# A change to a kernel

A Trainium2 kernel in Tile. Each change is traced through the code before it is run; then its result is given, and at the end why.

## The inputs

From the reference program:

~~~python
D_MODEL = 1024
BATCH = 1
SEQ = 256
DEPTH = 1
N_HEADS = 8
HEAD_DIM = 64
ATTN_WIDTH = N_HEADS * HEAD_DIM
MOBA_BLOCK = 256
MOBA_TOPK = 3
Q_CHUNK = 64
ROPE_THETA = 500000.0
ROT_DIM = HEAD_DIM // 4
CONV_GROUPS = 8
CONV_WIDTH = 512
CONV_K = 3
D_FF = 2816
FFN_CONV_K = 3
GATE_WIDTH = 2 * D_MODEL
IN_WIDTH = 3 * ATTN_WIDTH + 3 * CONV_WIDTH + GATE_WIDTH
DEEPNORM_ALPHA = (2.0 * DEPTH) ** 0.25
DEEPNORM_BETA = (8.0 * DEPTH) ** -0.25
LN_EPS = 1e-5
kernel_name = "hybrid_moba_shortconv_convffn_deepnorm"
_drawn_inputs = setup_inputs
def setup_inputs(seed: int = 0) -> dict:
    key = jax.random.key(seed)
    ks = jax.random.split(key, 16)
    f32 = jnp.float32
    nrm = lambda k, shape, s: jax.random.normal(k, shape, f32) * s
    return {
        "x": jax.random.normal(ks[0], (BATCH, SEQ, D_MODEL), f32),
        "positions": jnp.broadcast_to(jnp.arange(SEQ, dtype=jnp.int32), (BATCH, SEQ)),
        "w_in": nrm(ks[1], (DEPTH, D_MODEL, IN_WIDTH), D_MODEL ** -0.5),
        "b_gate": nrm(ks[2], (DEPTH, GATE_WIDTH), 0.1),
        "w_attn_out": nrm(ks[3], (DEPTH, ATTN_WIDTH, D_MODEL), ATTN_WIDTH ** -0.5),
        "conv_w_mix": nrm(ks[4], (DEPTH, CONV_K, CONV_WIDTH), CONV_K ** -0.5),
        "w_conv_out": nrm(ks[5], (DEPTH, CONV_WIDTH, D_MODEL), CONV_WIDTH ** -0.5),
        "w_o": nrm(ks[6], (DEPTH, D_MODEL, D_MODEL), DEEPNORM_BETA * D_MODEL ** -0.5),
        "ln1_g": 1.0 + nrm(ks[7], (DEPTH, D_MODEL), 0.02),
        "ln1_b": nrm(ks[8], (DEPTH, D_MODEL), 0.02),
        "w_up": nrm(ks[9], (DEPTH, D_MODEL, 2 * D_FF), D_MODEL ** -0.5),
        "conv_w_ffn": nrm(ks[10], (DEPTH, FFN_CONV_K, 2 * D_FF), FFN_CONV_K ** -0.5),
        "w_down": nrm(ks[11], (DEPTH, D_FF, D_MODEL), DEEPNORM_BETA * D_FF ** -0.5),
        "ln2_g": 1.0 + nrm(ks[12], (DEPTH, D_MODEL), 0.02),
        "ln2_b": nrm(ks[13], (DEPTH, D_MODEL), 0.02),
    }
def setup_inputs(seed=0):
    import zlib
    import numpy as np
    out = dict(_drawn_inputs(seed))
    spreads = {}
    factors = {'b_gate': 5.188, 'ln1_g': 2.749, 'ln1_b': 2.867, 'ln2_g': 2.891, 'ln2_b': 2.747}
    for name, (base, spread) in spreads.items():
        noise = np.random.default_rng([zlib.crc32(name.encode()), seed]).standard_normal(out[name].shape)
        drawn = base * np.exp(spread * noise) if base else spread * noise
        out[name] = __import__('jax').numpy.asarray(drawn.astype(out[name].dtype))
    for name, factor in factors.items():
        out[name] = (out[name] * factor).astype(out[name].dtype)
    return out
~~~

## The kernel

This version passes the check below. Parts that the changes do not touch are left out, as marked.

~~~python
import math
from contextlib import ExitStack
import concourse.bass as bass
import concourse.tile as tile
from concourse import mybir
from concourse._compat import with_exitstack
F32 = mybir.dt.float32
F32R = mybir.dt.float32r
BF16 = mybir.dt.bfloat16
I32 = mybir.dt.int32
U16 = mybir.dt.uint16
AF = mybir.ActivationFunctionType
ALU = mybir.AluOpType
P = 128
S = 256
D = 1024
KT = D // P
H = 8
HD = 64
AW = 512
CW = 512
DFF = 2816
NP = DFF // P
ALPHA = 2.0 ** 0.25
EPS = 1e-5
SCALE = 1.0 / math.sqrt(HD)
NEG = -1e30
INV_FREQ = [1.0, 0.1939227432012558, 0.03760603070259094, 0.007292664609849453,
            0.0014142135623842478, 0.00027424818836152554, 5.318295734468848e-05,
            1.0313385246263351e-05]
TWO_PI = 6.283185307179586
PI_LO = 3.1415925
MAGIC = 12582912.0
def two_pi_parts(n, bits):
    parts, rest = [], TWO_PI
    for _ in range(n):
        e = math.floor(math.log2(rest))
        q = 2.0 ** (e - bits + 1)
        c = math.floor(rest / q) * q
        parts.append(c)
        rest -= c
    parts.append(rest)
    return parts
CHUNK = 2048
PIECES = {0: (0, 512, 768, 1280, 1792), 1: (0, 768, 1792), **{c: (0, 1024, 2048) for c in range(36, 41)}}
OFF_B, OFF_C, OFF_H, OFF_G = 3 * AW, 3 * AW + CW, 3 * AW + 2 * CW, 3 * AW + 3 * CW
TAIL = 8
LAST = 4
DOWNS = {3: 2, 4: 1, 5: 2, 6: 2, 7: 1, 8: 2, 9: 2, 10: 2}
def ffn_order():
    out, d = [], 0
    for c in range(NP // 2):
        out.extend(("up", c, v) for v in range(4))
        for _ in range(DOWNS.get(c, 0)):
            out.append(("dn", d, 0))
            d += 1
    out.extend(("dn", i, 0) for i in range(d, NP))
    assert d == NP - TAIL
    return out
def plan():
    chunks, units, first = [], [], {}
    def chunk(*us):
        c, off = len(chunks), 0
        chunks.append([])
        for k, n, blocks in us:
            chunks[c].append(len(units))
            units.append((c, off, k, n, blocks))
            off += k * n
        assert off <= CHUNK
    def mark(name):
        first[name] = len(units)
    def rows(w, k):
        chunk(*[(1, D, [(w, k + u, k + u + 1, 0, D)]) for u in range(2)])
    mark("qkv")
    for k in range(KT):
        chunk((1, S, [("xT", k, k + 1, 0, S)]),
              (2, 512, [("w_in", k, k + 1, 0, 1024)]),
              (1, 512, [("w_in", k, k + 1, 1024, 1536)]))
    for off in (OFF_H, OFF_C, OFF_B):
        mark(off)
        for half in range(2):
            chunk(*[(2, 512, [("w_in", k, k + 1, off, off + 512) for k in (4 * half + 2 * u, 4 * half + 2 * u + 1)])
                    for u in range(2)])
    for nb in range(4):
        mark(("g", nb))
        for half in range(2):
            chunk(*[(2, 512, [("w_in", k, k + 1, OFF_G + nb * 512, OFF_G + nb * 512 + 512)
                              for k in (4 * half + 2 * u, 4 * half + 2 * u + 1)]) for u in range(2)])
    for nh in range(2):
        for nm in ("co", "ao"):
            mark((nm, nh))
            chunk(*[(2, 512, [(nm, k, k + 1, nh * 512, nh * 512 + 512) for k in (2 * u, 2 * u + 1)]) for u in range(2)])
    mark("wo")
    for k in range(0, 8, 2):
        rows("w_o", k)
    order = ffn_order()
    for o in range(0, len(order), 2):
        us = []
        for e, (kind, c, v) in enumerate(order[o:o + 2]):
            if kind == "up":
                first.setdefault(("up", c), len(units) + e)
                us.append((2, 512, [("w_up", k, k + 1, a + (2 * c + i) * P, a + (2 * c + i + 1) * P)
                                    for k in (2 * v, 2 * v + 1) for i in range(2) for a in (0, DFF)]))
            else:
                first["dn", c] = len(units) + e
                us.append((1, D, [("w_dn", c, c + 1, 0, D)]))
        chunk(*us)
    return chunks, units, first
def transfers(chunks, units):
    out, at = [], 0
    for c, us in enumerate(chunks):
        end = units[us[-1]][1] + units[us[-1]][2] * units[us[-1]][3]
        cuts = PIECES.get(c, (0, end))
        assert cuts[-1] == end
        out.append([])
        for a, b in zip(cuts, cuts[1:]):
            out[c].append((a, b, at))
            at += P * (b - a)
    return out
@with_exitstack
def layer_kernel(ctx: ExitStack, tc: tile.TileContext, x, wpack, cpack, b_gate, ln1_g, ln1_b, ln2_g, ln2_b, out):
    nc = tc.nc
    cst = ctx.enter_context(tc.tile_pool(name="cst", bufs=1))
    big = ctx.enter_context(tc.tile_pool(name="big", bufs=1))
    wp = ctx.enter_context(tc.tile_pool(name="wp", bufs=1))
    tmp = ctx.enter_context(tc.tile_pool(name="tmp", bufs=1))
    psum = ctx.enter_context(tc.tile_pool(name="psum", bufs=4, space=bass.MemoryType.PSUM))
    single = ExitStack()
    ps_pool = single.enter_context(tc.tile_pool(name="qk", bufs=2, space=bass.MemoryType.PSUM))
    ctx.enter_context(tc.manual_schedule())
    def acc_bank(name):
        return psum.tile([P, 512], F32, tag="acc", name=name)
    def ps_bank(name):
        return ps_pool.tile([P, 512], F32, tag="ps", name=name)
    def scratch(shape, name, bufs=None, tag="scr"):
        return tmp.tile(shape, F32, tag=tag, name=name, bufs=bufs or 5)
    halves = None
    xr = None
    RAW_BUFS, HL_BUFS = 4, 11
    RAW_HOMES = {4: "d8", 5: "e8", 6: "rows", 7: "x"}
    EARLY = RAW_BUFS + len(RAW_HOMES)
    chunks, plan_units, U = plan()
    blocks = transfers(chunks, plan_units)
    units = [dict(chunk=c, off=off, shape=(k, n), h=None, l=None) for c, off, k, n, _ in plan_units]
    raws = []
    hold = []
    def issue_dma(c):
        c = min([c] + hold)
        while len(raws) <= c and len(raws) < len(chunks):
            i = len(raws)
            if i in RAW_HOMES:
                t = big.tile([P, CHUNK], F32, tag=RAW_HOMES[i], name=f"raw{i}")
            else:
                t = wp.tile([P, CHUNK], F32, tag="raw", name=f"raw{i}", bufs=RAW_BUFS)
            raws.append(t)
            for j, (a, b, off) in enumerate(blocks[i]):
                queue = nc.scalar if i == 0 and j % 2 else nc.sync
                queue.dma_start(t[:, a:b], wpack[off:off + P * (b - a)].rearrange("(p n) -> p n", p=P))
    def issue_ready():
        while len(raws) < len(chunks) and all(units[u]["l"] is not None for u in chunks[len(raws) - RAW_BUFS]):
            n = len(raws)
            issue_dma(n)
            if len(raws) == n:
                return
    def load_xr():
        nonlocal xr
        xr = big.tile([P, 2, D], F32, tag="x", name="xr")
        nc.sync.dma_start(xr, x[0].rearrange("(t p) d -> p t d", p=P))
    LAST_UNITS = [U["dn", i] for i in range(NP - LAST, NP)]
    negmean = cst.tile([P, LAST], F32, name="negmean")
    unread = []
    def alloc(u, part, tag):
        k, n = units[u]["shape"]
        units[u][part] = wp.tile([P, k, n], F32R, tag=tag, name=f"{tag}{u}", bufs=HL_BUFS)
    def split_start(u):
        issue_dma(units[u]["chunk"] + RAW_BUFS - 1)
        alloc(u, "h", "wh")
        alloc(u, "l", "wl")
        return units[u]["h"], units[u]["l"]
    def split_h(u):
        issue_dma(units[u]["chunk"] + RAW_BUFS - 1)
        alloc(u, "h", "wh")
        if u in LAST_UNITS:
            j = LAST_UNITS.index(u)
            if j == 0:
                unread.append(big.tile([P, D], F32, tag="x", name="unread"))
            nc.scalar.activation(unread[0], raw_of(u)[:, 0], AF.Copy, scale=-1.0 / D, accum_out=negmean[:, j:j + 1])
            nc.scalar.activation(units[u]["h"], raw_of(u), AF.Identity, bias=negmean[:, j:j + 1])
        else:
            nc.scalar.activation(units[u]["h"], raw_of(u), AF.Copy)
    def split_l(u):
        alloc(u, "l", "wl")
        if u in LAST_UNITS:
            j = LAST_UNITS.index(u)
            nc.vector.scalar_tensor_tensor(units[u]["l"], raw_of(u), negmean[:, j:j + 1], units[u]["h"].bitcast(F32),
                                           op0=ALU.add, op1=ALU.subtract)
        else:
            nc.vector.tensor_tensor(units[u]["l"], raw_of(u), units[u]["h"].bitcast(F32), op=ALU.subtract)
    def raw_of(u):
        un = units[u]
        k, n = un["shape"]
        return raws[un["chunk"]][:, un["off"]:un["off"] + k * n].rearrange("p (k n) -> p k n", k=k)
    def split_part(u, k0, k1, eng=None):
        un = units[u]
        hl_split(un["h"][:, k0:k1], un["l"][:, k0:k1], raw_of(u)[:, k0:k1], eng)
    def split(u, eng=None):
        if u < len(units) and units[u]["h"] is None:
            split_start(u)
            split_part(u, 0, units[u]["shape"][0], eng)
        elif u < len(units) and units[u]["l"] is None:
            split_l(u)
    def low(l, src, h):
        nc.vector.tensor_tensor(l, src, h.bitcast(F32), op=ALU.subtract)
    def hl_split(h, l, src, eng=None):
        nc.scalar.activation(h, src, AF.Copy)
        (eng or nc.vector).tensor_tensor(l, src, h.bitcast(F32), op=ALU.subtract)
    issue_dma(1)
    warm = acc_bank("warm")
    def warm_up(n):
        some = nc.const_aps.tensor(1.0, (P, P), BF16)
        for i in range(n):
            nc.tensor.matmul(warm[:, 0:P], some, some, start=True, stop=True)
    warm_up(31)
    mask = scratch([P, 512], "mask", tag="fc", bufs=2)
    for c in range(3):
        nc.gpsimd.memset(mask[:, c * P:(c + 1) * P], 0.0)
    nc.gpsimd.affine_select(out=mask[:, 256:384], in_=mask[:, 256:384], compare_op=ALU.is_ge, fill=NEG, base=0,
                            pattern=[[-1, P]], channel_multiplier=1)
    nc.gpsimd.affine_select(out=mask[:, 0:128], in_=mask[:, 0:128], compare_op=ALU.is_ge, fill=NEG, base=0,
                            pattern=[[-1, P]], channel_multiplier=1)
    MASK = [mask[:, 0:128], mask[:, 128:384]]
    PCOL = [slice(0, 128), slice(128, 384)]
    neghalf = cst.tile([P, 1], F32, name="neghalf")
    nc.gpsimd.memset(neghalf, -0.5)
    neghalf2 = cst.tile([P, 1], F32, name="neghalf2")
    ones32 = cst.tile([P, 2], F32, name="ones32")
    nc.gpsimd.memset(ones32, 1.0)
    ones = cst.tile([P, 2], F32R, name="ones")
    invf = cst.tile([P, 8], F32, name="invf")
    for i, f in enumerate(INV_FREQ):
        nc.gpsimd.memset(invf[:, i:i + 1], f)
    consts = cst.tile([P, 146 + 2 * KT], F32, name="consts")
    nc.sync.dma_start(consts, cpack)
    posi = consts[:, 144:146].bitcast(I32)
    LN1G, LN1B = (consts[:, 146 + i * KT:146 + (i + 1) * KT] for i in range(2))
    xT = big.tile([P, KT, 2, S], F32R, tag="xT", name="xT")
    xh, xl = xT[:, :, 0], xT[:, :, 1]
    def w_ffn(tap, j):
        return consts[:, tap * 44 + j:tap * 44 + j + 1]
    def w_mix(tap, j):
        return consts[:, 132 + tap * 4 + j:133 + tap * 4 + j]
    cs = cst.tile([P, 2, 2, 8], F32, name="cs")
    RT = {}
    def rope_tables(part):
        if part == 2:
            nc.scalar.activation(cs, RT["r"], AF.Sin)
            return
        parts = two_pi_parts(6, 4)
        if part == 1:
            n, r = RT["n"], RT["r"]
            for c in parts[1:]:
                nc.vector.scalar_tensor_tensor(r, n, -c, r, op0=ALU.mult, op1=ALU.add)
            nc.vector.tensor_scalar(r[:, 0], r[:, 0], math.pi / 2, None, op0=ALU.add)
            nc.vector.tensor_scalar(r, r, PI_LO, -PI_LO, op0=ALU.min, op1=ALU.max)
            return
        temps = scratch([P, 88], "rope_temps", tag="z", bufs=1)
        posf = temps[:, 0:2]
        nc.vector.tensor_copy(posf, posi)
        ang = temps[:, 2:18].rearrange("p (t i) -> p t i", t=2)
        nc.vector.tensor_tensor(ang, posf[:, :, None].to_broadcast([P, 2, 8]),
                                invf[:, None, :].to_broadcast([P, 2, 8]), op=ALU.mult)
        n = RT["n"] = temps[:, 18:50].rearrange("p (f t i) -> p f t i", f=2, t=2)
        r = RT["r"] = temps[:, 50:82].rearrange("p (f t i) -> p f t i", f=2, t=2)
        for f, ph in ((0, 0.25), (1, 0.0)):
            nc.vector.tensor_scalar(n[:, f], ang, 1.0 / TWO_PI, ph, op0=ALU.mult, op1=ALU.add)
        nc.vector.tensor_scalar(n, n, MAGIC, MAGIC, op0=ALU.add, op1=ALU.subtract)
        for f in range(2):
            nc.vector.scalar_tensor_tensor(r[:, f], n[:, f], -parts[0], ang, op0=ALU.mult, op1=ALU.add)
    def mm3(o, ah, al, bh, bl, start, stop):
        nc.tensor.matmul(o, ah, bh, start=start, stop=False)
        nc.tensor.matmul(o, ah, bl, start=False, stop=False)
        nc.tensor.matmul(o, al, bh, start=False, stop=stop)
    def unit_rows(u, k0, banks, ah, al, first, last, ts=(0, 1)):
        un = units[u]
        nk = un["shape"][0]
        for t in ts:
            for k in range(nk):
                mm3(banks[t], ah[:, k0 + k, t * P:(t + 1) * P], al[:, k0 + k, t * P:(t + 1) * P],
                    un["h"][:, k, :], un["l"][:, k, :], first and k == 0, last and k == nk - 1)
    LA = 4
    MIXW = (0, 0, 0, 0)
    MIXS = (10, 10, 8, 11)
    YH = (5, 6, 7, 8, 8, 9, 10, 10, 11, 11, 12, 13, 13, 14, 14, 15, 16, 17, 17, 18, 18, 18, 18, 18)
    YL = (4, 5, 6, 7, 8, 8, 9, 10, 10, 11, 11, 11, 12, 13, 13, 14, 14, 16, 17, 17, 18, 18, 18, 18)
    QK = [ps_pool.tile([P, 2, AW], F32, tag="qk", name=f"qk{t}") for t in range(2)]
    qkH = qkHT = None
    qkT = big.tile([P, 2, 2, KT, P], F32R, tag="b16", name="qkT")
    vpt = big.tile([P, 3584], F32R, tag="c16", name="vpt")
    vp = vpt[:, 0:2048].rearrange("p (t g n) -> p t g n", t=2, g=4)
    PT = vpt[:, 2048:3584].rearrange("p (a j n) -> p a j n", a=2, j=2)
    aT = yT = None
    def qk_plain(t, m):
        nonlocal qkH
        if qkH is None:
            qkH = big.tile([P, 2, 2, 2 * AW], U16, tag="rows", name="qkH")
        src = QK[t][:, m].bitcast(U16).rearrange("p (h d w) -> p w h d", d=HD, w=2)
        dst = qkH[:, t].rearrange("p w (m h d) -> p w m h d", m=2, d=HD)
        nc.scalar.activation(dst[:, :, m, :, 16:HD], src[:, :, :, 16:HD], AF.Copy)
    def rope(t):
        xv = QK[t].rearrange("p a (h d) -> p (a h) d", d=HD)[:, :, 0:16].rearrange("p h (i f) -> p h i f", i=2)
        a = scratch([P, 16, 2, 8], f"ra{t}")
        b = scratch([P, 16, 2, 8], f"rb{t}")
        co = cs[:, 0, t][:, None, None, :].to_broadcast([P, 16, 2, 8])
        si = cs[:, 1, t][:, None, None, :].to_broadcast([P, 16, 2, 8])
        nc.vector.tensor_tensor(a, xv, co, op=ALU.mult)
        nc.vector.tensor_tensor(b, xv, si, op=ALU.mult)
        nc.vector.tensor_tensor(a[:, :, 0, :], a[:, :, 0, :], b[:, :, 1, :], op=ALU.subtract)
        nc.vector.tensor_tensor(a[:, :, 1, :], a[:, :, 1, :], b[:, :, 0, :], op=ALU.add)
        dst = qkH[:, t].rearrange("p w (h d) -> p w h d", d=HD)[:, :, :, 0:16]
        nc.vector.tensor_copy(dst, a.rearrange("p h i f -> p (h i f)").bitcast(U16).rearrange("p (h d w) -> p w h d", d=16, w=2))
    def qk_transpose(t):
        nonlocal qkHT
        if qkHT is None:
            qkHT = big.tile([P, 2, 16, P], U16, tag="x", name="qkHT")
        nc.sync.dma_start_transpose(qkHT[:, t], qkH[:, t].rearrange("p w n -> p (w n)"))
    QW = {}
    def qk_words(e, t):
        w = QW[e, t] = scratch([P, 2, S], f"qw{e}{t}", tag="pr", bufs=2)
        src = qkHT[:, t].rearrange("p (w m g) q -> p w m (g q)", w=2, m=2)[:, :, :, e * 256:(e + 1) * 256]
        dst = w.rearrange("p m n -> p (m n)").bitcast(U16)
        if STEPS["qwE"][2 * e + t]:
            nc.vector.tensor_copy(dst.rearrange("p (m n w) -> p w m n", m=2, w=2), src)
        else:
            nc.scalar.activation(dst.rearrange("p (m n w) -> p m n w", m=2, w=2), src.rearrange("p w m n -> p m n w"), AF.Copy)
    def qk_part(a, e, t):
        return qkT[:, a, t].rearrange("p (m g) q -> p m (g q)", m=2)[:, :, e * 256:(e + 1) * 256]
    def qk_h(e, t):
        nc.scalar.activation(qk_part(0, e, t), QW[e, t], AF.Copy)
    def qk_l(e, t):
        low(qk_part(1, e, t), QW[e, t], qk_part(0, e, t))
    SB, SM, PR = {}, {}, {}
# ... lines 342 to 354 left out
    def masked(p):
        st = tmp.tile([P, 16], F32, tag="st", name=f"st{p}", bufs=4)
        if p == 2:
            SM["late"] = big.tile([P, 2, 2, 384], F32, tag="rows", name="sm23")
# ... lines 359 to 362 left out
        for t in (1, 0):
            for j in range(2):
                nc.vector.tensor_tensor_reduce(
                    out=sm[:, j, PCOL[t]], in0=SB[p][j][:, t * 256:t * 256 + P * (t + 1)],
                    in1=lows[:, j] if t == 0 else MASK[t], scale=SCALE,
                    scalar=-3.0e38, op0=ALU.add, op1=ALU.max, accum_out=st[:, 2 * t + j:2 * t + j + 1])
        nc.vector.tensor_scalar(st[:, 4:8], st[:, 0:4], -1.0, None, op0=ALU.mult)
        SM[p] = (sm, st)
    def exps(p):
        sm, st = SM[p]
        for t in range(2):
            for j in range(2):
                i = 2 * t + j
                nc.scalar.activation(sm[:, j, PCOL[t]], sm[:, j, PCOL[t]], AF.Exp, bias=st[:, 4 + i:5 + i],
                                     accum_out=st[:, 8 + i:9 + i])
        PR[p] = (sm, st)
    def normalize(p):
        pr, st = PR[p]
        nc.vector.reciprocal(st[:, 12:16], st[:, 8:12])
        for t in range(2):
            for j in range(2):
                i = 2 * t + j
                nc.vector.tensor_scalar(pr[:, j, PCOL[t]], pr[:, j, PCOL[t]], st[:, 12 + i:13 + i], None, op0=ALU.mult)
    def words(p):
        return PR[p][0].rearrange("p j n -> p (j n)").bitcast(U16).rearrange("p (n h) -> p h n", h=2)
    def probs_halves(p):
        nonlocal halves
        if p == 0:
            halves = big.tile([P, 2, 1536], U16, tag="x", name="halves")
        nc.vector.tensor_copy(halves[:, 0].rearrange("p (h n) -> p h n", h=2), words(p))
    def probs_T(p):
        nc.sync.dma_start_transpose(halves[:, 1].rearrange("p (m q) -> p m q", q=P), halves[:, 0])
    def probs_words(p):
        src = halves[:, 1].rearrange("p (h n) -> p h n", h=2)
        if STEPS["wE"][p]:
            nc.vector.tensor_copy(words(p), src)
        else:
            nc.scalar.activation(words(p).rearrange("p h n -> p n h"), src.rearrange("p h n -> p n h"), AF.Copy)
    def probs_h(p):
        nc.scalar.activation(PT[:, 0], PR[p][0], AF.Copy)
    def probs_l(p):
        low(PT[:, 1], PR[p][0], PT[:, 0])
    def attend(p):
        o = PR[p, "o"] = [ps_bank(f"av{p}_{j}").rearrange("p (a s) -> p a s", a=2) for j in range(2)]
        for j in range(2):
            js = slice(j * P, (j + 1) * P)
            nc.tensor.matmul(o[j], vp[:, 0, p, js], PT[:, :, j, 0:256], start=True, stop=False)
            nc.tensor.matmul(o[j][:, :, P:S], vp[:, 1, p, js], PT[:, :, j, 256:384], start=False, stop=True)
    def attend_out(p):
        PR[p, "c"] = [scratch([P, 2, S], f"ac{p}_{j}") for j in range(2)]
        for j in range(2):
            nc.scalar.activation(PR[p, "c"][j][0:HD], PR[p, "o"][j][HD:P], AF.Copy)
    def attend_sum(p):
        c, o = PR[p, "c"], PR[p, "o"]
        for j in range(2):
            nc.vector.tensor_tensor(c[0][j * HD:(j + 1) * HD], o[j][0:HD], c[j][0:HD], op=ALU.add)
        nc.vector.tensor_tensor(c[0][:, 0], c[0][:, 0], c[0][:, 1], op=ALU.add)
    def attend_h(p):
        nonlocal aT
        if aT is None:
            aT = big.tile([P, 4, 2, S], F32R, tag="d8", name="aT")
        nc.scalar.activation(aT[:, p, 0, :], PR[p, "c"][0][:, 0], AF.Copy)
    def attend_l(p):
        low(aT[:, p, 1, :], PR[p, "c"][0][:, 0], aT[:, p, 0, :])
    beside = {}
    def at(u, part, f, *a):
        beside.setdefault(u, {}).setdefault(part, []).append((f, a))
    def at_once(u, part, f, *a):
        beside.setdefault(u, {}).setdefault(part, []).insert(0, (f, a))
    done = {"h": 0, "l": 0}
    SPLIT_LAST = U[("up", 0)] + 2
    def slot(u, products=None):
# ... lines 435 to 440 left out
        while done["h"] <= min(u + ahead[0], SPLIT_LAST):
            if units[done["h"]]["h"] is None:
                split_h(done["h"])
            done["h"] += 1
        for f, a in mine.get("act2", []) + mine.get("first", []):
            f(*a)
        while done["l"] <= min(u + ahead[1], SPLIT_LAST):
# ... lines 448 to 452 left out
    def v_parts(t):
        o = vp[:, t].rearrange("p g (a d) -> p g a d", d=HD)
        return o[:, :, 0:4:2], o[:, :, 1:4:2], banks[2][t].rearrange("p (g j d) -> p g j d", g=4, j=2)
    def evac_v():
        for t in range(2):
            h, _, b = v_parts(t)
            nc.scalar.activation(h, b, AF.Copy)
    def v_low(t):
        h, l, b = v_parts(t)
        low(l, b, h)
    def open_ps():
        nonlocal ps_pool
        single.close()
        ps_pool = single.enter_context(tc.tile_pool(name="ps", bufs=4, space=bass.MemoryType.PSUM))
    C0 = U[OFF_H]
    EARLY_SPLITS = C0 + 6
    STEPS = dict(vl=[3, 0],
# ... lines 470 to 503 left out
    AHEAD = list(zip(STEPS["lah"], STEPS["lal"]))
    def on(engine, step, f, *a):
        u, part = divmod(step, 2)
        at(C0 + u, (("act", "act2"), ("first", "dve"))[engine][part], f, *a)
    for t in range(2):
        at(C0, "first", rope, t)
        at(C0, "first", qk_transpose, t)
    for t in range(2):
        on(1, STEPS["vl"][t], v_low, t)
    at(C0 + 2, "first", open_ps)
    for i in range(4):
        on(STEPS["qwE"][i], STEPS["qw"][i], qk_words, i // 2, i % 2)
# ... lines 516 to 533 left out
    def x_split(k):
        issue_dma(max(k + RAW_BUFS - 1, min(k, RAW_BUFS) + EARLY - 1))
        if k == 1:
            nc.vector.tensor_copy(xh[:, k, :], raws[k][:, 0:S])
            low(xl[:, k, :], raws[k][:, 0:S], xh[:, k, :])
        else:
            hl_split(xh[:, k, :], xl[:, k, :], raws[k][:, 0:S])
    def qkv_split(k):
        if k < KT:
            x_split(k)
            u = U["qkv"] + 3 * k + 1
            if k < 3:
                split_start(u)
                split_part(u, 0, 1)
                split_part(u, 1, 2)
            split(u)
            split(u + 1)
    def qkv_weights(k, m):
        ua, ub = (units[U["qkv"] + 3 * k + 1 + e] for e in range(2))
        return (ub["h"][:, 0, :], ub["l"][:, 0, :]) if m == 2 else (ua["h"][:, m, :], ua["l"][:, m, :])
    banks = [[QK[t][:, m] for t in range(2)] for m in range(2)] + [[acc_bank(f"v{t}") for t in range(2)]]
    def qkv_passes(k, m, ts, ps):
        wh, wl = qkv_weights(k, m)
        for t in ts:
            for p in ps:
                nc.tensor.matmul(banks[m][t], (xl if p == 2 else xh)[:, k, t * P:(t + 1) * P], wl if p == 1 else wh,
                                 start=k == 0 and p == 0, stop=k == KT - 1 and p == 2)
    def low_last(k, m):
        for p in (0, 2, 1):
            qkv_passes(k, m, (0, 1), (p,))
    w0, wh0, wl0 = (a[:, 0] for a in (raw_of(1), *split_start(1)))
    def first_q(c, ps):
        cc = slice(c * 256, c * 256 + 256)
        for p in ps:
            for t in range(2):
                nc.tensor.matmul(banks[0][t][:, cc], (xl if p == 2 else xh)[:, 0, t * P:(t + 1) * P],
                                 (wl0 if p == 1 else wh0)[:, cc], start=c == 0 and p == 0, stop=False)
# ... lines 571 to 579 left out
    for c in range(2):
        cc = slice(c * 256, c * 256 + 256)
        low(wl0[:, cc], w0[:, cc], wh0[:, cc])
        first_q(c, (1,))
    w1, h1, l1 = (a[:, 1] for a in (raw_of(1), units[1]["h"], units[1]["l"]))
    nc.scalar.activation(h1[:, 0:256], w1[:, 0:256], AF.Copy)
    nc.vector.tensor_copy(h1[:, 256:512], w1[:, 256:512])
    low(l1, w1, h1)
    low_last(0, 1)
    w2, h2, l2 = (a[:, 0] for a in (raw_of(2), *split_start(2)))
    nc.scalar.activation(h2[:, 0:256], w2[:, 0:256], AF.Copy)
    nc.vector.tensor_copy(h2[:, 256:512], w2[:, 256:512])
# ... lines 592 to 617 left out
    CB = {}
    z16 = big.tile([P, 4096], U16, tag="e8", name="z16")
    b16 = big.tile([P, 4096], U16, tag="d8", name="b16")
    def planes(a):
        return a.rearrange("p (w n) -> p w n", w=2)
    def h_copy(t):
        CB["z", t] = scratch([P, 512], f"cz{t}")
        nc.scalar.activation(CB["z", t], CB["h"][t], AF.Copy)
    def z_mul(t):
        nc.vector.tensor_tensor(CB["z", t], CB["c"][t], CB["z", t], op=ALU.mult)
    def z_halves(t):
        dst, src = planes(z16[:, t * 1024:(t + 1) * 1024]), CB["z", t].bitcast(U16).rearrange("p (n w) -> p w n", w=2)
        if STEPS["zhE"][t]:
            nc.vector.tensor_copy(dst, src)
        else:
            nc.scalar.activation(dst, src, AF.Copy)
    def turn(t, a):
        nc.sync.dma_start_transpose(a[:, 2048:].rearrange("p (m t q) -> p m t q", t=2, q=P)[:, :, t], a[:, t * 1024:(t + 1) * 1024])
    def turned(a, pr):
        return planes(a[:, 2048:])[:, :, pr * 512:(pr + 1) * 512].rearrange("p w (e s) -> p w e s", e=2)
    def join(eng, dst, src):
        if eng:
            nc.vector.tensor_copy(dst, src)
        else:
            nc.scalar.activation(dst.rearrange("p w e s -> p e s w"), src.rearrange("p w e s -> p e s w"), AF.Copy)
    def conv1(pr):
        z = CB["z", "T", pr] = scratch([P, 2, S + 2], f"z{pr}", tag="z", bufs=1)
        nc.vector.memset(z[:, :, 0:2], 0.0)
        dst = z.rearrange("p e s -> p (e s)").bitcast(U16).rearrange("p (e s w) -> p w e s", e=2, w=2)[:, :, :, 2:S + 2]
        join(STEPS["c1E"][pr], dst, turned(z16, pr))
    def b_halves(t):
        nc.scalar.activation(planes(b16[:, t * 1024:(t + 1) * 1024]), CB["b"][t].bitcast(U16).rearrange("p (n w) -> p w n", w=2), AF.Copy)
        turn(t, b16)
    def b_words(pr):
        CB["b", pr] = scratch([P, 2, S], f"cb{pr}")
        dst = CB["b", pr].rearrange("p e s -> p (e s)").bitcast(U16).rearrange("p (e s w) -> p w e s", e=2, w=2)
        join(STEPS["bjE"][pr], dst, turned(b16, pr))
    def conv2_act(pr, e):
        if e == 0:
            CB["t", pr] = scratch([P, 2, S], f"ct{pr}")
        nc.scalar.activation(CB["t", pr][:, e], CB["z", "T", pr][:, e, 2:S + 2], AF.Copy, scale=w_mix(2, 2 * pr + e))
    def conv2_dve(pr, e):
        z, t = CB["z", "T", pr], CB["t", pr]
        for tap in (1, 0):
            nc.vector.scalar_tensor_tensor(t[:, e], z[:, e, tap:S + tap], w_mix(tap, 2 * pr + e), t[:, e],
                                           op0=ALU.mult, op1=ALU.add)
    def conv3(pr):
        t = CB["t", pr]
        nc.vector.tensor_tensor(t, CB["b", pr], t, op=ALU.mult)
    def conv4_act(pr):
        nonlocal yT
        if yT is None:
            yT = big.tile([P, 4, 2, S], F32R, tag="e8", name="yT")
        nc.scalar.activation(yT[:, 2 * pr:2 * pr + 2, 0, :], CB["t", pr], AF.Copy)
    def conv4_dve(pr):
        low(yT[:, 2 * pr:2 * pr + 2, 1, :], CB["t", pr], yT[:, 2 * pr:2 * pr + 2, 0, :])
# ... lines 674 to 688 left out
    GB = {}
    gates = None
    def bias_load(nb):
        b = GB["bias", nb] = scratch([P, 512], f"bg{nb}", tag="fc", bufs=2)
        nc.sync.dma_start(b, bass.AP(tensor=b_gate.tensor, offset=b_gate.offset + nb * 512, ap=[[0, P], [1, 512]]))
    def gate_part(nb, t):
        return gates[:, t, nb * 512:(nb + 1) * 512]
    def gate_add(nb, t):
        nonlocal gates
        if gates is None:
            gates = big.tile([P, 2, 2 * D], F32, tag="b16", name="gates")
        nc.vector.tensor_tensor(gate_part(nb, t), GB[nb][t], GB["bias", nb], op=ALU.add)
    def gate(nb, t):
        nc.scalar.activation(gate_part(nb, t), gate_part(nb, t), AF.Sigmoid)
    for nb in range(4):
        at(U["g", nb] - (6 if nb < 1 else 3), "dve", bias_load, nb)
        for t in range(2):
            at(U["g", nb] + 4, "first", gate_add, nb, t)
            at(U["g", nb] + 5, ("act", "act2")[t], gate, nb, t)
    for nm, off in (("h", OFF_H), ("c", OFF_C), ("b", OFF_B)):
# ... lines 709 to 712 left out
    def load_ln(tag, name, vectors):
        t = big.tile([P, 2, D], F32, tag=tag, name=name)
        for i, g in enumerate(vectors):
            nc.sync.dma_start(t[:, i, :], bass.AP(tensor=g.tensor, offset=g.offset, ap=[[0, P], [1, D]]))
        return t
    def load_ln1():
        nonlocal ln1
        ln1 = load_ln("rows", "ln1", (ln1_g, ln1_b))
# ... lines 721 to 726 left out
    mT = big.tile([P, 2, KT, S], F32R, tag="c16", name="mT")
    mix16 = big.tile([P, 4, 2, 1024], U16, tag="xT", name="mix16")
    Y0, W0 = U["co", 0], U["wo"]
    M = {}
    def mix_mul(t, nh, e):
        m = M[t, nh, "m", e] = scratch([P, 512], f"m{t}{nh}{e}")
        nc.vector.tensor_tensor(m, gate_part(2 * e + nh, t), M.pop((t, nh, e)), op=ALU.mult)
    def mix_add(t, nh):
        m = M[t, nh, "m", 0]
        nc.vector.tensor_tensor(m, m, M.pop((t, nh, "m", 1)), op=ALU.add)
    def mix_half(t, nh, turned):
        return mix16[:, 2 * t + nh, turned]
    def mix_halves(t, nh):
        nc.scalar.activation(planes(mix_half(t, nh, 0)), M.pop((t, nh, "m", 0)).bitcast(U16).rearrange("p (n w) -> p w n", w=2), AF.Copy)
        nc.sync.dma_start_transpose(mix_half(t, nh, 1).rearrange("p (m q) -> p m q", q=P), mix_half(t, nh, 0))
    def mix_words(t, nh):
        w = M[t, nh, "w"] = scratch([P, 512], f"mw{t}{nh}")
        if MIXW[2 * nh + t]:
            nc.vector.tensor_copy(w.bitcast(U16).rearrange("p (n w) -> p w n", w=2), planes(mix_half(t, nh, 1)))
        else:
            nc.scalar.activation(w.bitcast(U16).rearrange("p (n w) -> p n w", w=2), planes(mix_half(t, nh, 1)).rearrange("p w n -> p n w"), AF.Copy)
    def mix_part(a, t, nh):
        return mT[:, a, 4 * nh:4 * nh + 4, t * P:(t + 1) * P]
    def mix_h(t, nh):
        nc.scalar.activation(mix_part(0, t, nh), M[t, nh, "w"].rearrange("p (j t) -> p j t", t=P), AF.Copy)
    def mix_l(t, nh):
        low(mix_part(1, t, nh), M[t, nh, "w"].rearrange("p (j t) -> p j t", t=P), mix_part(0, t, nh))
    def y_rows(s):
        t, nh, e, v = s // 4 % 2, s // 8, 1 - s // 2 % 2, s % 2
        un, src = units[U[("ao", "co")[e], nh] + v], (aT, yT)[e]
        if v == 0:
            M[t, nh, e] = ps_bank(f"y{t}{nh}{e}")
        for k in range(2):
            mm3(M[t, nh, e], src[:, 2 * v + k, 0, t * P:(t + 1) * P], src[:, 2 * v + k, 1, t * P:(t + 1) * P],
                un["h"][:, k], un["l"][:, k], v == 0 and k == 0, v == 1 and k == 1)
    Y = {}
    def y_at(s, part, f, *a):
        Y.setdefault((s, part), []).append((f, a))
    for i in range(4):
        t, nh = i % 2, i // 2
        y_at(4 * i + 2, "first", mix_mul, t, nh, 1)
        y_at(4 * i + 4, "first", mix_mul, t, nh, 0)
        y_at(4 * i + 4, "first", mix_add, t, nh)
        y_at(4 * i + 4, "post", mix_halves, t, nh)
        y_at(4 * i + MIXS[i], "act" if MIXW[i] == 0 else "first", mix_words, t, nh)
        y_at(4 * i + MIXS[i] + (MIXW[i] == 1), "act", mix_h, t, nh)
        y_at(4 * i + MIXS[i] + 1, "first", mix_l, t, nh)
    def y_slot(s, h, l):
        mine = beside.pop(Y0 + s, {})
        assert s < 4 or not mine
        for f, a in Y.pop((s, "act"), []) + mine.get("act", []):
            f(*a)
        if s == 16:
            hold.append(len(raws) - 1)
        while done["h"] <= h:
            if units[done["h"]]["h"] is None:
                split_h(done["h"])
            done["h"] += 1
        for f, a in mine.get("act2", []) + mine.get("first", []) + Y.pop((s, "first"), []):
            f(*a)
        while done["l"] <= l:
# ... lines 788 to 799 left out
    pairs = ctx.enter_context(tc.tile_pool(name="pairs", bufs=2, space=bass.MemoryType.PSUM))
    def ps_pair(name):
        return pairs.tile([P, 2, 512], F32, tag="pair", name=name)
    def norm_stats(r, stats, pieces):
        mv = tmp.tile([P, 4], F32, tag="mv", name="mv", bufs=4)
        nc.vector.bn_aggr(mv[:, 0:2], stats[:, 0:pieces, :])
        nc.gpsimd.tensor_tensor(mv[:, 3:4], mv[:, 1:2], neghalf, op=ALU.pow)
        return mv
    def norm_apply(o, r, mv, g, b):
        nc.vector.scalar_tensor_tensor(o, r, mv[:, 0:1], g, op0=ALU.subtract, op1=ALU.mult)
        nc.vector.scalar_tensor_tensor(o, o, mv[:, 3:4], b, op0=ALU.mult, op1=ALU.add)
    x1 = big.tile([P, 2, D], F32, tag="d8", name="x1")
    x1T = big.tile([P, KT, 2, S], F32R, tag="xT", name="x1T")
    def with_eps(stats):
        nc.vector.tensor_scalar(stats[:, 0, 2:3], stats[:, 0, 2:3], EPS * D, None, op0=ALU.add)
    def residual(t, nh, bank, res, r, stats, piece, c0, c1):
        nc.vector.scalar_tensor_tensor(r[:, c0:c1], res[:, t, c0:c1], ALPHA, bank[:, c0 - nh * 512:c1 - nh * 512],
                                       op0=ALU.mult, op1=ALU.add)
        nc.vector.bn_stats(stats[:, piece, :], r[:, c0:c1])
        if piece == 0:
            with_eps(stats)
    def wo_rows(k, t, banks, nhs=(0, 1)):
        un = units[U["wo"] + k]
        for nh in nhs:
            mm3(banks[nh], mT[:, 0, k, t * P:(t + 1) * P], mT[:, 1, k, t * P:(t + 1) * P],
                un["h"][:, 0, nh * 512:(nh + 1) * 512], un["l"][:, 0, nh * 512:(nh + 1) * 512], k == 0, k == 7)
    r1 = [xr[:, t] for t in range(2)]
    st1 = [tmp.tile([P, 4, 6], F32, tag="stats", name=f"stats{t}", bufs=2) for t in range(2)]
# ... lines 828 to 837 left out
    mv0 = norm_stats(r1[0], st1[0], 2)
    assert not beside
    nc.scalar.activation(ones, ones32, AF.Copy)
    banks = [acc_bank(f"o1{nh}") for nh in range(2)]
# ... lines 842 to 847 left out
    def x1_half(t, i, turned):
        if t not in X1H:
            X1H[t] = big.tile([P, 2, 2048], U16, tag="e8", name=f"x1h{t}")
        return X1H[t][:, turned, 2 * X1_PIECES[i]:2 * X1_PIECES[i + 1]]
    def norm_part(t, i, between=None, *a):
        cc = slice(X1_PIECES[i], X1_PIECES[i + 1])
        if t == 0:
            norm_apply(x1[:, t, cc], r1[t][:, cc], mv1[t], ln1[:, 0, cc], ln1[:, 1, cc])
        else:
            nc.vector.tensor_scalar(x1[:, t, cc], r1[t][:, cc], mv1[t][:, 0:1], mv1[t][:, 3:4], op0=ALU.subtract, op1=ALU.mult)
        if between:
            between(*a)
        nc.scalar.activation(x1_half(t, i, 0).rearrange("p (w n) -> p w n", w=2),
                             x1[:, t, cc].bitcast(U16).rearrange("p (n w) -> p w n", w=2), AF.Copy)
        nc.sync.dma_start_transpose(x1_half(t, i, 1).rearrange("p (m q) -> p m q", q=P), x1_half(t, i, 0))
    def x1_high(t, i):
        n = X1_PIECES[i + 1] - X1_PIECES[i]
        js = slice(X1_PIECES[i] // P, X1_PIECES[i + 1] // P)
        w = scratch([P, n], f"x1w{t}{i}")
        nc.scalar.activation(w.bitcast(U16).rearrange("p (n w) -> p n w", w=2),
                             x1_half(t, i, 1).rearrange("p (w n) -> p n w", w=2), AF.Copy)
        ts, w = slice(t * P, (t + 1) * P), w.rearrange("p (j t) -> p j t", t=P)
        for j in range(js.start, js.stop) if t else ():
            o = w[:, j - js.start]
            nc.scalar.activation(o, o, AF.Identity, scale=LN1G[:, j:j + 1], bias=LN1B[:, j:j + 1])
        nc.scalar.activation(x1T[:, js, 0, ts], w, AF.Copy)
        return x1T[:, js, 1, ts], w, x1T[:, js, 0, ts]
    FT = {}
    PB = {}
    def f_tile(i):
        g = i // 8
        if g not in FT:
            FT[g] = big.tile([P, 8, 2, S], F32R, tag=("b16", "c16", "b16")[g], name=f"f{g}")
        return FT[g][:, i % 8]
    def ffn1_act(i):
        PB["c", i] = scratch([P, 2, S], f"fc{i}", tag="fc", bufs=2)
        for a, j in ((0, i), (1, NP + i)):
            nc.scalar.activation(PB["c", i][:, a], PB[i][:, a * S:(a + 1) * S], AF.Copy, scale=w_ffn(2, j))
    def ffn1_dve(i):
        pb = PB[i]
        for a, j in ((0, i), (1, NP + i)):
            c = PB["c", i][:, a]
            nc.vector.scalar_tensor_tensor(c[:, 1:S], pb[:, a * S:a * S + S - 1], w_ffn(1, j), c[:, 1:S],
                                           op0=ALU.mult, op1=ALU.add)
            nc.vector.scalar_tensor_tensor(c[:, 2:S], pb[:, a * S:a * S + S - 2], w_ffn(0, j), c[:, 2:S],
                                           op0=ALU.mult, op1=ALU.add)
    def ffn2_act(i):
        PB["s", i] = scratch([P, S], f"fs{i}")
        nc.scalar.activation(PB["s", i], PB["c", i][:, 0], AF.Silu)
    def ffn2_dve(i):
        PB["f", i] = scratch([P, S], f"ff{i}")
        nc.vector.tensor_tensor(PB["f", i], PB.pop(("s", i)), PB.pop(("c", i))[:, 1], op=ALU.mult)
    def ffn3_act(i):
        nc.scalar.activation(f_tile(i)[:, 0, :], PB["f", i], AF.Copy)
    def ffn3_dve(i):
        ft = f_tile(i)
        nc.vector.tensor_tensor(ft[:, 1, :], PB.pop(("f", i)), ft[:, 0, :].bitcast(F32), op=ALU.subtract)
    UT = {}
    def rows_halves(c, t):
        if c not in UT:
            UT[c] = big.tile([P, 4096], U16, tag=("rows", "x")[c % 2], name=f"up16_{c}")
        half = UT[c][:, t * 1024:(t + 1) * 1024]
        nc.scalar.activation(half.rearrange("p (w n) -> p w n", w=2),
                             PB["rows", c][t].bitcast(U16).rearrange("p (n w) -> p w n", w=2), AF.Copy)
        turned = UT[c][:, 2048:4096].rearrange("p (m t q) -> p m t q", t=2, q=P)
        nc.sync.dma_start_transpose(turned[:, :, t], half)
    def rows_words(c, i, eng):
        PB[2 * c + i] = scratch([P, 512], f"pb{2 * c + i}")
        src = UT[c][:, 2048:4096].rearrange("p (w i n) -> p i w n", w=2, i=2)[:, i]
        if eng:
            nc.vector.tensor_copy(PB[2 * c + i].bitcast(U16).rearrange("p (n w) -> p w n", w=2), src)
        else:
            nc.scalar.activation(PB[2 * c + i].bitcast(U16).rearrange("p (n w) -> p n w", w=2), src.rearrange("p w n -> p n w"),
                                 AF.Copy)
    def nothing(*_):
        pass
    def words_act(i):
        if JOIN[i] == 0:
            rows_words(i // 2, i % 2, 0)
    def words_dve(i):
        if JOIN[i] == 1:
            rows_words(i // 2, i % 2, 1)
    def rows_act(c):
        for t in range(2):
            rows_halves(c, t)
    JOIN = {i: 1 for i in range(NP)}
    FFN = ((nothing, nothing), (ffn1_act, ffn1_dve), (ffn2_act, ffn2_dve), (ffn3_act, ffn3_dve),
           (rows_act, nothing), (words_act, words_dve))
    hold.append(units[u0 + 8]["chunk"])
    norm_part(0, 0)
    norm_part(0, 1)
    split_h(u0 + 4)
    for f, a in Y.pop((24, "first")):
        f(*a)
    for nh in range(2):
        for k in range(4, 8):
            wo_rows(k, 1, banks, (nh,))
    norm_part(0, 2)
    split_h(u0 + 5)
    split_l(u0 + 4)
    residual(1, 0, banks[0], xr, r1[1], st1[1], 0, 0, 512)
    low(*x1_high(0, 0))
    low(*x1_high(0, 1))
    split_h(u0 + 3)
    split_l(u0 + 5)
    residual(1, 1, banks[1], xr, r1[1], st1[1], 1, 512, 1024)
    last = x1_high(0, 2)
    mv1.append(norm_stats(r1[1], st1[1], 2))
    low(*last)
    split_h(u0 + 6)
    norm_part(1, 0)
    norm_part(1, 1)
    split_l(u0 + 3)
    norm_part(1, 2, split_h, u0 + 7)
    hold.clear()
    issue_ready()
    split_l(u0 + 6)
    split_l(u0 + 7)
    low(*x1_high(1, 0))
    low(*x1_high(1, 1))
    for i, op in enumerate((ALU.mult, ALU.add)):
        nc.vector.tensor_tensor(x1[:, 1], x1[:, 1], ln1[:, i], op=op)
    def block_rows(c, v, t, bank):
        unit_rows(U[("up", c)] + v, 2 * v, {t: bank}, x1T[:, :, 0], x1T[:, :, 1], v == 0, v == 3, ts=(t,))
    dacc = [[acc_bank(f"d{t}{nh}") for nh in range(2)] for t in range(2)]
    def down(i, ts=(0, 1), nhs=(0, 1)):
        un = units[U["dn", i]]
        ft = f_tile(i)
        for t in ts:
            for nh in nhs:
                mm3(dacc[t][nh], ft[:, 0, t * P:(t + 1) * P], ft[:, 1, t * P:(t + 1) * P],
                    un["h"][:, 0, nh * 512:(nh + 1) * 512], un["l"][:, 0, nh * 512:(nh + 1) * 512],
                    i == 0, i == (NP - 1 if t == 0 else NP - LAST - 1))
    def down_on(i, bank, c0, c1):
        un = units[U["dn", i]]
        ft = f_tile(i)
        for a, w in ((0, "h"), (0, "l"), (1, "h")):
            nc.tensor.matmul(bank, ft[:, a, P:2 * P], un[w][:, 0, c0:c1], start=False, stop=a == 1 and i == NP - 1,
                             skip_group_check=True)
    seq = [("h", (c, v + w, t), U[("up", c)] + v + w) for t in range(2) for v in (0, 2) for c in range(2) for w in range(2)]
    half_steps = len(seq)
    for kind, c, v in ffn_order()[8:]:
        seq.append(("u", (c, v), U[("up", c)] + v) if kind == "up" else ("d" if c < NP - TAIL else "t", c, U["dn", c]))
    tail_from = len(seq) - TAIL
    steps = {}
    def step(k, *stages):
        steps.setdefault(k, []).extend(stages)
    def tile_steps(k, i):
        step(k, (5, i))
        for st in (1, 2, 3):
            step(k + st, (st, i))
    for i, k in enumerate((16, 17, 18, 19)):
        tile_steps(k, i)
    for k, (kind, i, u) in enumerate(seq):
        if kind == "u" and i[1] == 3:
            step(k, (4, i[0]))
            for e in range(2):
                tile_steps(k + (2 if i[0] == NP // 2 - 1 else 3) + e, 2 * i[0] + e)
    seen, ahead_of = [], []
    for kind, i, u in seq:
        if u not in seen:
            seen.append(u)
        ahead_of.append(len(seen))
    done = {}
    def wanted(k, n):
        if k < half_steps:
            return min(16, (9, 9, 10)[k - 5] - (n == LA) if k < 8 else k + 3 - (n == LA))
        return ahead_of[min(len(seq) - 1, k + n)]
    def slot(k, stages):
        if k >= half_steps:
            issue_ready()
        for st, i in stages:
            FFN[st][0](i)
        la = LA + (k >= 18) + (k >= 22) + (k >= 30) + (k >= 56)
        while done["h"] < wanted(k, la + 1):
            split_h(seen[done["h"]])
            done["h"] += 1
        first = k >= tail_from + 2
        for st, i in stages if first else ():
            FFN[st][1](i)
        while done["l"] < wanted(k, la):
            split_l(seen[done["l"]])
            done["l"] += 1
        for st, i in () if first else stages:
            FFN[st][1](i)
    done.update(h=8, l=8)
    for c in range(4):
        issue_dma(units[u0 + 2 * c]["chunk"] + RAW_BUFS - 1)
    PB["rows", 0], PB["rows", 1] = ([ps_pair(f"u{c}_0")[:, 0], acc_bank(f"u{c}_1")] for c in range(2))
    hold.append(units[u0 + 16]["chunk"])
    for k, (kind, i, u) in enumerate(seq[:tail_from]):
        if k == half_steps:
            hold.clear()
        if kind == "h":
            c, v, t = i
            block_rows(c, v, t, PB["rows", c][t])
            if k == 5:
                low(*x1_high(1, 2))
            if k in (8, 9):
                rows_halves(k - 8, 0)
            if t == 1 and v == 3:
                rows_halves(c, 1)
            if k < 5:
                continue
        elif kind == "u":
            c, v = i
            if v == 0:
                pair = ps_pair(f"u{c}")
                PB["rows", c] = [pair[:, t] for t in range(2)]
            for t in range(2):
                block_rows(c, v, t, pair[:, t])
        else:
            down(i)
        slot(k, steps.pop(k, []))
        if k == 40:
            ln2 = load_ln("e8", "ln2", (ln2_g, ln2_b))
    T0 = NP - TAIL
    for k in range(TAIL):
        if k == TAIL - 2:
            down(T0, (1,), (0,))
        down(T0 + k, (0,), (0, 1) if k < TAIL - 2 else (0,))
        slot(tail_from + k, steps.pop(tail_from + k, []))
    assert not steps
    for k in range(TAIL - 2, TAIL):
        down(T0 + k, (0,), (1,))
    for nh in range(2):
        for k in range(1 - nh, TAIL - LAST):
            down(T0 + k, (1,), (nh,))
    sums = tmp.tile([P, 8], F32, tag="sums", name="sums", bufs=1)
    def seed(c, o, bank, cc):
        nc.vector.scalar_tensor_tensor(o, x1[:, 1, cc], ALPHA, bank, op0=ALU.mult, op1=ALU.add, accum_out=sums[:, c:c + 1])
    cols3 = (slice(0, 512), slice(512, 768), slice(768, D))
    pairs = [ps_pair(f"e{c}") for c in range(2)]
    tail_banks = (dacc[1][0], *(pair[:, 0, 0:256] for pair in pairs))
    r0 = x1[:, 0]
    stats = tmp.tile([P, 4, 6], F32, tag="stats", name="rstats", bufs=2)
    for nh in range(2):
        residual(0, nh, dacc[0][nh], x1, r0, stats, nh, nh * 512, nh * 512 + 512)
    mv = norm_stats(r0, stats, 2)
    seed(0, dacc[1][0], dacc[1][0], cols3[0])
    for c in range(2):
        cc = slice(c * 512, (c + 1) * 512)
        norm_apply(r0[:, cc], r0[:, cc], mv, ln2[:, 0, cc], ln2[:, 1, cc])
        if c == 0:
            for e in (1, 2):
                seed(e, tail_banks[e], dacc[1][1][:, 256 * e - 256:256 * e], cols3[e])
            nc.vector.tensor_tensor(sums[:, 3:4], sums[:, 1:2], sums[:, 2:3], op=ALU.add)
            nc.vector.tensor_scalar(sums[:, 4:5], sums[:, 0:1], sums[:, 3:4], -1.0 / D, op0=ALU.add, op1=ALU.mult)
    nc.sync.dma_start(out[0, 0:P, :], r0)
    for bank, cc in zip(tail_banks, cols3):
        for i in range(NP - LAST, NP):
            down_on(i, bank, cc.start, cc.stop)
    res = wp.tile([P, CHUNK], F32, tag="raw", name="res", bufs=RAW_BUFS)
    stats = tmp.tile([P, 4, 6], F32, tag="stats", name="rstats1", bufs=2)
    mv = tmp.tile([P, 4], F32, tag="mv", name="mv", bufs=4)
    def scaled(c):
        nc.vector.scalar_tensor_tensor(res[:, cols3[c]], tail_banks[c], sums[:, 4:5], ln2[:, 0, cols3[c]],
                                       op0=ALU.add, op1=ALU.mult)
    for piece, bank in enumerate((tail_banks[0][:, 0:256], tail_banks[0][:, 256:512], *tail_banks[1:])):
        nc.vector.bn_stats(stats[:, piece, :], bank)
        if piece == 1:
            with_eps(stats)
        if piece in (1, 2):
            scaled(piece - 1)
    nc.vector.bn_aggr(mv[:, 0:2], stats)
    nc.gpsimd.tensor_tensor(mv[:, 3:4], mv[:, 1:2], neghalf, op=ALU.pow)
    scaled(2)
    for cc in (slice(0, 256), slice(256, 640), slice(640, D)):
        nc.vector.scalar_tensor_tensor(res[:, cc], res[:, cc], mv[:, 3:4], ln2[:, 1, cc], op0=ALU.mult, op1=ALU.add)
        nc.sync.dma_start(out[0, P:2 * P, cc], res[:, cc])
_INS = ['x', 'b_gate', 'ln1_g', 'ln1_b', 'ln2_g', 'ln2_b']
def packed(inputs):
    import numpy as np
    f = {k: np.asarray(v) for k, v in inputs.items()}
    mats = dict(xT=f["x"][0].T, w_in=f["w_in"][0], ao=f["w_attn_out"][0], co=f["w_conv_out"][0], w_o=f["w_o"][0],
                w_up=f["w_up"][0], w_dn=f["w_down"][0])
    chunks, units, _ = plan()
    rows = np.zeros((len(chunks), P, CHUNK), np.float32)
    for c, off, k, n, blocks in units:
        for w, k0, k1, c0, c1 in blocks:
            m = (k1 - k0) * (c1 - c0)
            rows[c, :, off:off + m] = mats[w][k0 * P:k1 * P, c0:c1].reshape(k1 - k0, P, c1 - c0).transpose(1, 0, 2).reshape(P, m)
            off += m
    wpack = np.concatenate([rows[c, :, a:b].ravel() for c, cuts in enumerate(transfers(chunks, units)) for a, b, _ in cuts])
    cpack = np.concatenate([f["conv_w_ffn"][0].reshape(3, 2 * NP, P).transpose(2, 0, 1).reshape(P, 6 * NP),
                            f["conv_w_mix"][0].reshape(3, 4, P).transpose(2, 0, 1).reshape(P, 12),
                            f["positions"][0].astype(np.int32).reshape(2, P).T.copy().view(np.float32),
                            f["ln1_g"].reshape(KT, P).T, f["ln1_b"].reshape(KT, P).T], axis=1)
    return dict(wpack=wpack, cpack=np.ascontiguousarray(cpack))
def kernel(**inputs):
    import numpy as np
    import concourse.bacc as bacc
    from concourse.bass_utils import run_bass_kernel_spmd
    nc = bacc.Bacc("TRN2", target_bir_lowering=False, num_devices=1, dynamic_dma_scratch_size=256)
    arrays, aps = {}, {}
    for name, a in {**{n: np.ascontiguousarray(inputs[n]) for n in _INS}, **packed(inputs)}.items():
        arrays[f"in_{name}"] = a
        aps[name] = nc.dram_tensor(f"in_{name}", a.shape, mybir.dt.from_np(a.dtype), kind="ExternalInput").ap()
    o = nc.dram_tensor("out_0", (1, S, D), F32, kind="ExternalOutput").ap()
    with tile.TileContext(nc) as tc:
        layer_kernel(tc, *(aps[n] for n in ("x", "wpack", "cpack", "b_gate", "ln1_g", "ln1_b", "ln2_g", "ln2_b")), o)
    r = run_bass_kernel_spmd(nc, [arrays], core_ids=[0])
    return r.results[0]["out_0"]
~~~

## The check

Each version is built for the chip and then run in the instruction-level simulator with its race detector on. The run must end, and the outputs must be finite and agree with the reference within bounds. A version can fail by a data race, a semaphore race, a deadlock, NaN or inf, wrong values, a read of memory that it has not written, or a refusal by the build. The simulator fills memory that was never written with NaN and refuses most reads of bytes that still belong to an earlier tile. Tile gives a tile its slot at its first write; tiles of one tag take their slots in the order in which the code first writes them, while other ready work may be reordered; a deadlock over slots is found when the kernel is built.

## Change 1, to the kernel above

~~~diff
--- before.py
+++ after.py
@@ -180,14 +180,18 @@
     def split_h(u):
         issue_dma(units[u]["chunk"] + RAW_BUFS - 1)
         alloc(u, "h", "wh")
-        if u in LAST_UNITS:
-            j = LAST_UNITS.index(u)
-            if j == 0:
-                unread.append(big.tile([P, D], F32, tag="x", name="unread"))
-            nc.scalar.activation(unread[0], raw_of(u)[:, 0], AF.Copy, scale=-1.0 / D, accum_out=negmean[:, j:j + 1])
-            nc.scalar.activation(units[u]["h"], raw_of(u), AF.Identity, bias=negmean[:, j:j + 1])
-        else:
+        if u not in LAST_UNITS:
             nc.scalar.activation(units[u]["h"], raw_of(u), AF.Copy)
+            return
+        j = LAST_UNITS.index(u)
+        if j == 0:
+            unread.append(big.tile([P, D], F32, tag="x", name="unread"))
+            row_mean(0)
+        nc.scalar.activation(units[u]["h"], raw_of(u), AF.Identity, bias=negmean[:, j:j + 1])
+        if j + 1 < LAST:
+            row_mean(j + 1)
+    def row_mean(j):
+        nc.scalar.activation(unread[0], raw_of(LAST_UNITS[j])[:, 0], AF.Copy, scale=-1.0 / D, accum_out=negmean[:, j:j + 1])
     def split_l(u):
         alloc(u, "l", "wl")
         if u in LAST_UNITS:
@@ -1022,7 +1026,7 @@
         while done["h"] < wanted(k, la + 1):
             split_h(seen[done["h"]])
             done["h"] += 1
-        first = k >= tail_from + 2
+        first = k >= tail_from - 1
         for st, i in stages if first else ():
             FFN[st][1](i)
         while done["l"] < wanted(k, la):
~~~

### Trace

1. The diff, hunk by hunk.
   - `split_h`: the branch is inverted with an early `return`. For `LAST_UNITS` (dn 18..21), `unread` (tag "x") is still created at j = 0. `row_mean(0)` comes right after it, then the Identity that writes `h`, then `row_mean(j + 1)` ahead of the next unit's `split_h`. Touched: `unread`, `negmean[:, j]`, raw tiles of the next unit, tag "wh".
   - `row_mean(j)`: a new closure with the old Copy instruction, indexed by `LAST_UNITS[j]`.
   - second `slot`: `first` becomes true from `tail_from - 1` instead of `tail_from + 2`. The DVE halves of the FFN stages then precede `split_l` in three more slots. Touched: tags "scr", "fc", "wl", and the f tiles.

2. Numbers. `DOWNS` sums to 14, so `ffn_order` has 44 ups and 22 downs, 66 entries in 33 chunks. `seq` has 16 + 36 + 22 = 74 entries and `tail_from` = 66. Chunks before the FFN are 8 + 6 + 8 + 4 + 4 = 30, so the total is 63 (0..62). dn 18 is order entry 62, so dn 18 and 19 share chunk 61, and dn 20 and 21 share chunk 62.

3. Emission of the last h units. From k = 56, `la` = 4 + 4 = 8, so h runs to `ahead_of[k + 9]`. dn 18 sits at seq 70, so its `split_h` is in slot 61; dn 19 is in 62, dn 20 in 63, dn 21 in 64. The new ACT order is: slot 61 mean0, h18, mean1; slot 62 h19, mean2; slot 63 h20, mean3; slot 64 h21. The relative order of these seven after mean0 is the old order; only the slot in which mean1..mean3 are emitted moves one earlier.

4. Does each h have its mean? The Identity for j reads `bias=negmean[:, j:j + 1]`. Column 0 is written by `row_mean(0)` just above; columns 1..3 by the previous unit's call. `seen` follows `seq`, in which the downs ascend, so j arrives as 0, 1, 2, 3. For j = 3, `j + 1 < LAST` is false, so there is no index 4. All four columns are written once, before they are read.

5. Does `raws[...]` exist when `row_mean(j + 1)` indexes it? mean1 uses chunk 61, already in use. mean2 uses chunk 62. `split_h` starts with `issue_dma(units[u]["chunk"] + RAW_BUFS - 1)`, which for chunk 61 asks for 64 and is stopped by `len(raws) < len(chunks)`. `hold` was cleared at `k == half_steps`, so the clamp `min([c] + hold)` does not bite. Chunk 62 was already asked for by units of chunk 59 (59 + 3). No list overrun.

6. Could mean2, now a slot earlier, wait on something emitted after it? Raw 62 reuses the "raw" slot of raw 58, which holds dn 12 and 13 (order entries 56, 57; seq 64, 65). The last reader is `split_l` of dn 13: `wanted(k, 8)` reaches 65 at k = 57. That is on DVE well before slot 62 on the emission order, and its own input h was emitted at k = 56. The load therefore depends only on older work. Tile puts a wait on the DMA's completion before ACT reads. ACT may stall there on data from HBM, with no return path to ACT.

7. Tag "x": `unread` takes the slot of `up16_9`. c = 9 has v = 3 at k = 57, so tiles 18 and 19 do `rows_words` at slots 60 and 61. mean0 in slot 61 is emitted before `words_dve(19)` of slot 61, the last reader of `up16_9`. Question: is ACT able to wait for it without a cycle? That read needs the transposes of slot 57 and a "scr" slot. Before it DVE does `split_l` of seq 69 (dn 17), whose h was emitted in slot 60. In slot 61 `FFN[st][0]` calls precede `split_h`. None of that depends on mean0 or anything behind it on ACT. mean1 adds nothing, as it is behind h18 on the same queue. No cycle.

8. `unread` is written four times and never read, always by ACT; Tile orders the overlapping writes. `split_l` of dn 18 falls in slot 62 and reads `negmean[:, 0:1]`; mean1 wrote column 1 in slot 61 and mean2 column 2 in slot 62. The columns are disjoint, and even a tile-wide dependency would only point backwards. The operand `raw_of(...)[:, 0]` of a (1, D) unit is [P, 1024], matching `unread[0]`, in SBUF, legal for ACT.

9. Second hunk: which slots change? k = 65, 66, 67. Tiles 20 and 21: c = 10 has v = 3 at k = 63, and `tile_steps(k + 2 + e)` puts words 20 at 65 with its stages at 66, 67, 68, and words 21 at 66 with 67, 68, 69. For l, `wanted(65, 8)` = `ahead_of[73]`, all units, so `split_l` of dn 21 is in slot 65, and slots 66 and 67 have no l left. Only one pair swaps: `words_dve(20)` now precedes `split_l` of dn 21.

10. Is `words_dve(20)` able to run first? It reads `UT[10]`, whose transposes were issued in slot 63 after `rows_halves(10, t)` on ACT. These need only the PE products of k = 60..63, whose l units were made long before. It does not read dn 21's l. Its "scr" slot: the recent allocations are pb19 (61), fs18, ff18 (62), fs19, ff19 (63), then pb20. With five slots one is free by then: pb19's was last read by `ffn1_dve(19)` in slot 62. Clear.

11. Does anything need dn 21's l before that point? Its first user is a matmul in the tail, `down_on(21, ...)` or `down(21, ...)`, emitted after slot 65. Its "wl" slot is the one eleven units earlier, dn 10, whose matmuls come at seq 58, already emitted. The "scr" and "fc" allocation orders are unchanged because `split_l` takes only "wl". `raws` and `issue_ready` depend on slots, not on order inside one, so no DMA moves.

12. Values. Each mean has the same source, scale and accumulator column; each h and l the same formula. No arithmetic changes.

13. Weighing. The riskiest new access is mean2 in slot 62, which reads raw 62 before dn 20's own `split_h`; it closes with `issue_dma(units[u]["chunk"] + RAW_BUFS - 1)` and the l of dn 13 at k = 57. The next is the DVE swap in slot 65, which closes because neither instruction feeds the other. No fault was found; the version is expected to pass.

Verdict before the run: it passes the check (chance of passing: 95 in 100).

### Result

The version passed the check.

## Why change 1 passed

A near version deadlocked:

~~~text
DeadlockException: Deadlock detected!
Tile unread_2945 (needed by I-2946, InstActivation from kernel.py::192) is waiting for a slot of tag 'x' of pool 'big' (bufs=1); all of that tag's slots are held by up16_9_2882.
If the tiles on a line above must be live at the same time, raise bufs= for their tag or give some of them another tag.
  line 1149, in kernel: with tile.TileContext(nc) as tc:
~~~

From that version to this one:

~~~diff
--- before.py
+++ after.py
@@ -181,14 +181,16 @@
         issue_dma(units[u]["chunk"] + RAW_BUFS - 1)
         alloc(u, "h", "wh")
-        if u in LAST_UNITS:
-            j = LAST_UNITS.index(u)
-            nc.scalar.activation(units[u]["h"], raw_of(u), AF.Identity, bias=negmean[:, j:j + 1])
-        else:
+        if u not in LAST_UNITS:
             nc.scalar.activation(units[u]["h"], raw_of(u), AF.Copy)
-        if u + 1 in LAST_UNITS:
-            j = LAST_UNITS.index(u + 1)
-            if j == 0:
-                unread.append(big.tile([P, D], F32, tag="x", name="unread"))
-            nc.scalar.activation(unread[0], raw_of(u + 1)[:, 0], AF.Copy, scale=-1.0 / D, accum_out=negmean[:, j:j + 1])
+            return
+        j = LAST_UNITS.index(u)
+        if j == 0:
+            unread.append(big.tile([P, D], F32, tag="x", name="unread"))
+            row_mean(0)
+        nc.scalar.activation(units[u]["h"], raw_of(u), AF.Identity, bias=negmean[:, j:j + 1])
+        if j + 1 < LAST:
+            row_mean(j + 1)
+    def row_mean(j):
+        nc.scalar.activation(unread[0], raw_of(LAST_UNITS[j])[:, 0], AF.Copy, scale=-1.0 / D, accum_out=negmean[:, j:j + 1])
     def split_l(u):
         alloc(u, "l", "wl")
@@ -1025,5 +1027,5 @@
             split_h(seen[done["h"]])
             done["h"] += 1
-        first = k >= tail_from
+        first = k >= tail_from - 1
         for st, i in stages if first else ():
             FFN[st][1](i)
~~~

The fragile place is the first write of `unread`, because `tag="x"` has one slot and `up16_9` holds it until `words_dve(19)` in slot 61. `row_mean(0)` waits on ACT for that DVE read. It is emitted inside `split_h` of dn 18, at seq 70, which `wanted(61, 9)` reaches in slot 61. By then `FFN[st][0](i)` has already put `ffn1_act(18)` on ACT. In slot 61 DVE runs `split_l` of dn 17, then `ffn1_dve(18)`, then `words_dve(19)`, and all of these have their inputs ahead of the mean.

The near version wrote the first mean under `if u + 1 in LAST_UNITS:`, in `split_h` of dn 17 in slot 60. The mean then stood on ACT before `ffn1_act(18)`. `ffn1_dve(18)` needs that result and stands on DVE before `words_dve(19)`, the read that frees the slot. That closes a cycle. The message names `unread_2945`, I-2946 and the holder `up16_9_2882`; the path through `ffn1_act(18)` is read from the code and is likely.

The deciding rule, that a tile takes its slot at its first write and waits for the holder's release, comes from the stated check and the message. Later means reuse the slot already taken, so computing them one unit early claims no further slot. In slot 65 the reorder only swaps `words_dve(20)` with `split_l` of dn 21, which do not feed each other.

The trace in hindsight. Step 7 decided it: `FFN[st][0]` calls precede `split_h`. It did not list `ffn1_dve(18)`, which stands on DVE before `words_dve(19)` and is what ties the near version's cycle.

Step 11 is false in "eleven units earlier, dn 10, whose matmuls come at seq 58". dn 21 is seq 73, and every unit, ups included, takes a "wl" slot, so eleven earlier is seq 62, `("up", 10)` with v = 2. Its matmuls are emitted at k = 62, still before slot 65, so the conclusion stands.

The pass settles the tag "x" doubt of step 7 and the early raw read of step 6 for the simulator. A run on the chip is not run. No step rested on the left-out lines.

To carry over. When a write that first claims a one-slot tag moves earlier on ACT, list what DVE must finish before the old tile's last read, and check that each ACT input of that work is emitted before the moved write.
